# A change to a kernel

A Trainium2 kernel in raw Bass. Each change is traced through the code before it is run; then its result is given, and at the end why.

## The inputs

From the reference program:

~~~python
D_MODEL = 1024
BATCH = 1
SEQ = 512
DEPTH = 1
DEC_BATCH = 8
DEC_SEQ = 4
PAST_LEN = 2048
PAGE_SIZE = 128
HEAD_DIM = 64
D_ATT = D_MODEL
N_ATT_HEADS = D_ATT // HEAD_DIM
D_SSM = D_MODEL
N_SSM_HEADS = D_SSM // HEAD_DIM
N_SSM_GROUPS = 2
D_STATE = 128
CONV_WIDTH = 4
CONV_DIM = D_SSM + 2 * N_SSM_GROUPS * D_STATE
SSD_CHUNK = 128
D_MIX = D_ATT + D_SSM
DILATED_CONFIGS = ((128, 1), (512, 4), (2048, 16))
MAX_WINDOW = 2048
ATT_BLOCK = 128
PEER_HEADS = 8
PEER_NKEYS = 128
PEER_EXPERTS = PEER_NKEYS * PEER_NKEYS
PEER_TOPK = 16
PEER_DKEY = 256
PEER_BLOCK = 128
LN_EPS = 1e-5
RMS_EPS = 1e-5
ALPHA = (2 * DEPTH) ** 0.25
BETA = (8 * DEPTH) ** -0.25
Q_OFF = 0
K_OFF = D_ATT
V_OFF = 2 * D_ATT
Z_OFF = 3 * D_ATT
XBC_OFF = Z_OFF + D_SSM
DT_OFF = XBC_OFF + CONV_DIM
N_IN = DT_OFF + N_SSM_HEADS
kernel_name = 'hybrid_ssd_dilated_peer_step'
~~~

The reference program's inputs, by name, type and shape:

~~~text
x_prompt: float32 [1, 512, 1024]
x_sample: float32 [8, 4, 1024]
cache_k: float32 [1, 8, 2048, 16, 64]
cache_v: float32 [1, 8, 2048, 16, 64]
state_conv: float32 [1, 8, 3, 1536]
state_ssm: float32 [1, 8, 16, 64, 128]
w_in: float32 [1, 1024, 5648]
conv_w: float32 [1, 1536, 4]
conv_b: float32 [1, 1536]
dt_bias: float32 [1, 16]
a_log: float32 [1, 16]
d_skip: float32 [1, 16]
ssm_norm_g: float32 [1, 1024]
w_out: float32 [1, 2048, 1024]
ln1_g: float32 [1, 1024]
ln1_b: float32 [1, 1024]
peer_wq: float32 [1, 1024, 2048]
peer_keys: float32 [1, 2, 128, 128]
peer_u: float32 [1, 16384, 1024]
peer_v: float32 [1, 16384, 1024]
ln2_g: float32 [1, 1024]
ln2_b: float32 [1, 1024]
~~~

## The kernel

This version passes the check below. Parts that the changes do not touch are left out, as marked.

~~~python
import math
from contextlib import ExitStack
import numpy as np
import concourse.bass as bass
from concourse import mybir
F32 = mybir.dt.float32
U32 = mybir.dt.uint32
F32R = mybir.dt.float32r
I32 = mybir.dt.int32
ALU = mybir.AluOpType
ACT = mybir.ActivationFunctionType
AX = mybir.AxisListType
P = 128
D = 1024
DC = D // P
SEQ, NB, NT = 512, 8, 4
NS = NB * NT
TOK = SEQ + NS
HALF = TOK // 2
QT = SEQ // P
TILES = QT + 1
H, E = 16, 64
GR, N = 2, 128
# ... lines 24 to 34 left out
EPS = 1e-5
# ... lines 36 to 44 left out
def rows(i):
    return P if i < QT else NS
# ... lines 47 to 61 left out
def constants():
# ... lines 63 to 74 left out
    tri = (l <= i).astype(np.float32)
# ... lines 76 to 88 left out
    at, parts = {}, []
# ... lines 90 to 97 left out
class Steps:
    def __init__(self, sem):
        self.sem, self.base, self.n = sem, 0, 0
# ... lines 101 to 104 left out
    def wait(self, eng):
        eng.wait_ge(self.sem, self.base + self.n)
# ... lines 107 to 112 left out
def layer(nc, t):
    ctx = ExitStack()
    with ctx:
        def sem(name):
            return ctx.enter_context(nc.semaphore(name))
        KW = 256
# ... lines 119 to 133 left out
        def cut(at, *dims):
            n = int(np.prod(dims))
            assert at * KW + n <= 206 * KW, (at, dims)
            return shaped(arena[:, int(at * KW):int(at * KW) + n], dims)
# ... lines 138 to 142 left out
        def const(name):
            at, w = CONST_AT[name]
            return consts[:, at:at + w]
        ident, ones = const("ident"), const("ones")
        small = lambda at, *dims: cut(6.25 + at / KW, *dims)
        qk = cut(10, 16, TOK)
        vz = cut(44, TILES, 2 * D)
        mixT = cut(84, 16, TOK)
        xbc = cut(124, XF, 3 + TOK)
        xc = xbc[:, :, 3:]
# ... lines 153 to 160 left out
        nothing = overlay(67, TPAD - TOK)
# ... lines 162 to 166 left out
        vring = cut(101, 4, D)
        osb = cut(117, 2, P)
        sbias = cut(118, KEYS + 2 * NS - NT)
        qflat = [cut(121.75, 272), cut(122.8125, 272)]
        sdec, ptdec, ptnew = cut(153, KALL), cut(156.75, KB, P), cut(160.25, P)
        ksam = vz[NS:2 * NS, QT, 0:D]
        convw = small(0, XF, CW)
        convb = small(48, XF)
        dtb, alog, dskip = small(60, H), small(76, H), small(92, H)
        dt, dA = small(108, TILES, H), small(188, TILES, H)
# ... lines 177 to 184 stand in the diff
        bank = ctx.enter_context(nc.psum_tensor("bank", [P, 8, 512], F32))
        consts_in, dtw_in = sem("consts_in"), sem("dtw_in")
        x_in = [sem(f"x_in{s}") for s in range(2)]
        x_hi, x_lo, x_pad = sem("x_hi"), sem("x_lo"), sem("x_pad")
        w_raw = [sem(f"w_raw{s}") for s in range(4)]
# ... lines 190 to 193 left out
        zeroed = sem("zeroed")
        stored = sem("stored")
        dve_chain = Steps(sem("dve_chain"))
# ... lines 197 to 200 left out
        stores = [0]
        def store(eng, dst, src):
            eng.dma_start(dst, src).then_inc(stored, 16)
# ... lines 204 to 208 left out
        def copy_cache(sp, side, x):
# ... lines 210 to 212 left out
            sp.dma_start(cutout(t[dst], 0), cutout(t[src], NT * D)).then_inc(copied, 16)
# ... lines 214 to 233 left out
        def act_project(act):
            for c in range(DC):
                act.wait_ge(x_in[c // 4], 16)
                act.copy(xs[0][:, c, 0:TOK], xraw[:, c]).then_inc(x_hi, 1)
            act.wait_ge(dtw_in, 32)
            act.copy(dtw[0], dtw_raw).then_inc(x_hi, 1)
            def hi(x, s, free):
                act.wait_ge(w_raw[s], x * 16 + 16)
                act.wait_ge(*free)
                act.copy(ws[0][:, s], wraw[:, s]).then_inc(w_hi, 1)
# ... lines 244 to 255 left out
        def pool_project(pool):
# ... lines 257 to 259 left out
            for k in range(2):
                pool.tensor_copy(xs[k][:, :, TOK:], nothing.unsqueeze(1).to_broadcast([P, DC, TPAD - TOK])).then_inc(x_pad, 1)
            pool.memset(xbc[:, :, 0:3], 0.0).then_inc(zeroed, 1)
            pool.memset(dt, 0.0).then_inc(zeroed, 1)
            with pool.Fori(0, BLOCKS // 4) as x:
                for s in range(4):
                    pool.wait_ge(w_hi, x * 4 + (s + 1))
                    pool.tensor_tensor(ws[1][:, s], wraw[:, s], ws[0][:, s].bitcast(F32), ALU.subtract).then_inc(w_lo, 1)
# ... lines 268 to 326 left out
        after = {}
# ... lines 328 to 351 left out
            after["dA"] = step(dve.scalar_tensor_tensor(
                dA, dt, -1.0, negA.unsqueeze(1).to_broadcast([P, TILES, H]), ALU.mult, ALU.mult))
# ... lines 354 to 402 left out
        s_free, exp_done, scaled, turned, pt_kept, pv_done, att_kept = (
# ... lines 404 to 466 left out
            pe.wait_ge(dve_chain.sem, after["dA"])
# ... lines 468 to 566 left out
        def dve_attend(dve):
# ... lines 568 to 591 left out
            def dec_bias(b):
# ... lines 593 to 598 left out
                dve.scalar_tensor_tensor(sdec[:, KEYS:KALL], bank[:, 6, NEWK:NEWK + NS], E ** -0.5, sbias[:, own:own + NS],
                                         ALU.mult, ALU.add).then_inc(d_biased, 1)
                dve.wait_ge(d_biased, b + 1)
                dve.tensor_reduce(dmax, sdec, AX.X, ALU.max, negate=True).then_inc(d_max, 1)
            def dec_norm(b):
                dve.wait_ge(d_exp, b + 1)
                dve_chain(dve.reciprocal(drec, dden))
                dve_chain.wait(dve)
                dve.tensor_scalar(sdec, sdec, drec, None, ALU.mult).then_inc(d_scaled, 1)
# ... lines 608 to 612 left out
            def dec_keep(b):
                dve.wait_ge(d_back, b + 1)
                for r in range(2):
                    dve.tensor_copy(mixT[E * r:E * r + E, 0:DC, SEQ + b * NT:SEQ + (b + 1) * NT].rearrange("p (g c) n -> p g c n", g=2),
                                    by_chunk(bank[E * r:E * r + E, 5, 0:272], r)).then_inc(d_out, 1)
            dve.wait_ge(zeroed, 4)
# ... lines 619 to 638 left out
        def act_attend(act):
            def exp(n):
                k = (n % QT + 1) * P
                act.wait_ge(max_ready, n + 1)
                act.activation(sst[:, n % 3, 0:k], sst[:, n % 3, 0:k], ACT.Exp, bias=nmax[:, n % 4:n % 4 + 1],
                               accum_out=den[:, n % 4:n % 4 + 1]).then_inc(exp_done, 1)
            def keep(n):
# ... lines 646 to 649 left out
                act.copy(ptst[:, n % 2, 0:k], bank[:, 2 + n % 2, 0:k]).then_inc(pt_kept, 1)
            def out(h):
                r = slice(E * (h % 2), E * (h % 2) + E)
                act.wait_ge(pv_done, QT * (h + 1))
                act.copy(mixT[r, h // 2, 0:SEQ], bank[r, 4, :]).then_inc(att_kept, 1)
            def dec_exp(b):
                act.wait_ge(d_max, b + 1)
                act.activation(sdec, sdec, ACT.Exp, bias=dmax, accum_out=dden).then_inc(d_exp, 1)
            def dec_kept(b, second):
                act.wait_ge(d_turned, 2 * b + 1 + second)
                if not second:
                    if b:
                        act.wait_ge(d_pv, b)
                    act.copy(ptdec[:, 0:4], bank[:, 7, :].rearrange("p (k n) -> p k n", n=P)).then_inc(d_kept, 1)
                else:
                    act_chain(act.copy(ptdec[:, 4:KB], bank[:, 7, 0:(KB - 4) * P].rearrange("p (k n) -> p k n", n=P)))
                    act.copy(ptnew[0:NS], bank[0:NS, 7, 3 * P:4 * P]).then_inc(d_kept, 1)
            act.wait_ge(ks_turned, 1)
            act.copy(ksam.rearrange("p (b n) -> p b n", b=2), bank[0:NS, 5:7, :]).then_inc(ks_kept, 1)
            for n in range(ROUNDS):
# ... lines 670 to 676 left out
                if n >= 7 and (n - 7) % QT == 0:
                    out((n - 7) // QT)
                for b, at in sample_steps(n):
                    if at in (5, 6):
# ... lines 681 to 693 stand in the diff
                instruction.then_inc(self.sem, 1)
            def wait(self, eng, i, name):
# ... lines 696 to 728 stand in the diff
            return a[0:r].rearrange("p (h e) -> p h e", e=E)
        def two_banks(b, r):
            return bank[0:r, b:b + 2, :].rearrange("p b (h e) -> p (b h) e", e=E)
        def sp_ssd(sp):
            sp.wait_ge(d_out, D_DONE)
            sp.wait_ge(att_kept, H)
            sp.dma_start(normg, t["ssm_norm_g"]).then_inc(normg_in, 16)
            for b in range(2):
                sp.dma_start(h0[:, b], t["state_ssm"][b]).then_inc(h0_in[b], 16)
            for x in range(11, 16):
# ... lines 739 to 744 stand in the diff
            dve_ssd.wait(act, QT, f"hn{b}")
            act.dma_start(t["o_hs"][b], hn[:, b % 2]).then_inc(hn_stored[b % 2], 16)
        def pool_ssd_run(pool):
            pool.wait_ge(d_out, D_DONE)
# ... lines 749 to 772 stand in the diff
                mm = pe.transpose(bank[:, b0 + c // 4, (c % 4) * P:(c % 4) * P + rows(n)], yo[0:rows(n), c * P:(c + 1) * P],
                                  ident[0:rows(n), 0:rows(n)])
            return mm
        def pe_state(pe, b):
            pe.wait_ge(h0_in[b % 2], 16 * (b // 2 + 1))
            if b:
                dve_ssd.wait(pe, QT, f"hn{b - 1}")
            else:
                act_ssd.wait(pe, QT, "out_kept")
# ... lines 782 to 990 stand in the diff
        wring = [cut(44 + 4 * g, D) for g in range(7)] + [cut(32, D)]
        fsb = cut(14, D)
        h1 = cut(186, TILES, D)
        hh = overlay(169, DC, TOK, kind=F32R), overlay(142, DC, TOK, kind=F32R)
        xres, lng, lnb, hpre = cut(118, 2, D), cut(126, D), cut(130, D), cut(134, 2, D)
        bst6, mv = small(784, 2, 12), small(808, 2, 2)
# ... lines 997 to 1003 left out
        def layer_norm(dve, n, i, dst, work, g, b, product, loaded):
# ... lines 1005 to 1016 left out
            lnm["var", n] = step.base + step.n
            dve.wait_ge(ln_root, n + 1)
            step(dve.reciprocal(mv[0:r, s, 1:2], mv[0:r, s, 1:2]))
            step.wait(dve)
            step(dve.tensor_scalar(x, x, mv[0:r, s, 0:1], mv[0:r, s, 1:2], ALU.subtract, ALU.mult))
            step.wait(dve)
            step(dve.tensor_tensor(x, x, g[0:r], ALU.mult))
            step.wait(dve)
            step(dve.tensor_tensor(dst, x, b[0:r], ALU.add))
            lnm["out", n] = step.base + step.n
        def act_root(act, n, i):
# ... lines 1028 to 1035 stand in the diff
                    sp.wait_ge(mixed, 2)
                elif u >= 0:
                    sp.wait_ge(w_used, u + 1 if u < 15 else 15 + 4 * ((u - 16) // 4 + 1))
                sp.dma_start(wring[v % 8], t["w_out"][:, v % 16]).then_inc(w_in[v % 8], 16)
            def residual(n):
                i = ORDER[n]
# ... lines 1042 to 1053 stand in the diff
                weights(c + 8)
                b = c - 2 + 2
                if 2 <= b < NB:
                    pe_ssd.wait(sp, QT, f"state{b - 2}")
                    dve_ssd.wait(sp, QT, f"hd{b - 2}")
                    sp.dma_start(h0[:, b % 2], t["state_ssm"][b]).then_inc(h0_in[b % 2], 16)
            residual(2)
            residual(3)
            for c in range(24, 48):
                weights(c)
            residual(4)
        def pe_out(pe):
# ... lines 1066 to 1073 left out
            for c in range(16):
                if c == 8:
                    act_ssd.wait(pe, 2, "out_kept")
# ... lines 1077 to 1089 left out
            for c in range(16):
                if c == 0:
                    pe.wait_ge(ln_step.sem, lnm["sum", 0])
                if c == 8:
                    act_ssd.wait(pe, 3, "out_kept")
# ... lines 1095 to 1097 left out
                if c % 4 == 3:
                    if c == 3:
                        act_ssd.wait(pe, QT, "last_kept")
# ... lines 1101 to 1109 left out
            for c in range(16):
                if c == 0:
                    pe.wait_ge(ln_step.sem, lnm["sum", 1])
                    act_ssd.wait(pe, QT, "out_kept")
# ... lines 1114 to 1143 left out
        def dve_out(dve):
# ... lines 1145 to 1148 left out
            def norm(n):
# ... lines 1150 to 1154 left out
                b0 = 6 if i == QT else 2 * (i % 2)
# ... lines 1156 to 1845 left out
~~~

## The check

Each version is built for the chip and then run in the instruction-level simulator with its race detector on. The run must end, and the outputs must be finite and agree with the reference within bounds. A version can fail by a data race, a semaphore race, a deadlock, NaN or inf, wrong values, a read of memory that it has not written, or a refusal by the build. The simulator fills memory that was never written with NaN and refuses most reads of bytes that still belong to an earlier tile.

## Change 1, to the kernel above

~~~diff
--- before.py
+++ after.py
@@ -177,8 +177,7 @@
         tmpa, tmpb = small(268, TILES, H), small(348, TILES, H)
         nmax, den, rden = small(428, 4), small(432, 4), small(436, 4)
         negA = small(440, H)
-        eacs, wend, etot = small(456, H), small(472, H), small(488, H)
-        wsum = small(504, H)
+        eacs, wend, etot = small(0, TILES, H), small(348, TILES, H), small(456, QT, H)
         stat = small(520, 8)
         dmax, dden, drec = small(441 + 450, 1), small(442 + 450, 1), small(443 + 450, 1)
         dAm, decs = small(528, NB * H), small(656, NB * H)
@@ -681,13 +680,9 @@
                         dec_kept(b, at == 6)
             out(H - 1)
         class Events:
-            def __init__(self, sem, names):
-                self.sem, self.counts, n = sem, {}, 0
-                for i in range(TILES):
-                    for name in names(i):
-                        n += 1
-                        self.counts[i, name] = n
-                self.seen = 0
+            def __init__(self, sem, order):
+                self.sem, self.seen = sem, 0
+                self.counts = {event: n + 1 for n, event in enumerate(order)}
             def count_done(self, i, name, instruction):
                 self.seen += 1
                 assert self.counts[i, name] == self.seen, (i, name)
@@ -696,33 +691,46 @@
                 eng.wait_ge(self.sem, self.counts[i, name])
         heads4 = range(4)
         seqs = range(NB)
-        pe_ssd = Events(sem("pe_ssd"), lambda i:
-            ["x_turned", "sums", "cb", "seg0", "seg1"] + (["out_turned"] if 0 < i < QT else []) + (["inter"] if i < QT else []) +
-            ["y0", "seg2", "y1", "seg3", "y2", "y3"] + (["state"] if i < QT else ["out_turned"] + [f"state{b}" for b in seqs] + ["last_turned"]))
-        act_ssd = Events(sem("act_ssd"), lambda i:
-            ["x_kept", "b_kept", "eacs", "etot", "cb_kept"] + (["out_kept"] if 0 < i < QT else []) + ["wexp", "E0", "E1", "E2", "E3", "zsilu"] +
-            (["out_kept"] if i == QT else []) + ["sq0", "sq1", "root"] + (["last_kept"] if i == QT else []))
-        dve_ssd = Events(sem("dve_ssd"), lambda i:
-            ["wdiff", "xdt", "xw"] + (["bmask"] if i == QT else []) + ["M0", "M1", "M2", "M3"] +
-            (["xD", "y_add"] + [x for b in seqs for x in (f"hd{b}", f"hn{b}")] + ["t_inter"] if i == QT else ["hd", "hn", "t_inter", "y_add", "xD"]) +
-            ["y_full", "u", "var", "rstd", "n0", "n1"])
-        pool_ssd = Events(sem("pool_ssd"), lambda i: (["dam", "cmask0", "cmask1"] if i == QT else []) + ["X0", "X1", "X2", "X3"])
+        def order(*parts):
+            return [(i, name) for i, names in parts for name in names.split()]
+        def chunks(*parts):
+            return [event for i in range(QT) for event in order(*((i + ahead, names) for ahead, least, names in parts if i + ahead >= least))]
+        def fronts(names):
+            return order(*((i, names) for i in range(TILES)))
+        def by_seq(*names):
+            return " ".join(f"{name}{b}" for b in seqs for name in names)
+        pe_ssd = Events(sem("pe_ssd"), fronts("x_turned sums cb") + order((0, "seg0 seg1")) +
+            chunks((0, 0, "state y0 seg2 inter y1 seg3 y2"), (1, 0, "seg0"), (0, 0, "y3"), (1, 0, "seg1"), (0, 1, "out_turned")) +
+            order((QT, "y0 seg2 y1 seg3 y2 y3 out_turned " + by_seq("state") + " last_turned")))
+        act_ssd = Events(sem("act_ssd"), fronts("x_kept b_kept cb_kept eacs etot wexp") + order((0, "E0 E1")) +
+            chunks((0, 0, "E2"), (-1, 0, "sq0 sq1"), (0, 0, "E3 zsilu"), (-1, 0, "root"), (1, 0, "E0 E1"), (0, 1, "out_kept")) +
+            order((QT, "E2"), (QT - 1, "sq0 sq1"), (QT, "E3 zsilu"), (QT - 1, "root"), (QT, "out_kept sq0 sq1 root last_kept")))
+        dve_ssd = Events(sem("dve_ssd"), order((0, "wdiff"), (1, "wdiff"), (0, "xdt xw"), (2, "wdiff"), (3, "wdiff"), (4, "wdiff"), (0, "hd M0 M1")) +
+            [event for i in range(QT) for event in order(
+                (i, "hn"), (i - 1, "y_full u" if i else ""), (i, "M2 t_inter M3"), (i - 1, "var rstd n0 n1" if i else ""),
+                (i + 1, "xdt xw" + (" hd" if i + 1 < QT else " bmask")), (i, "xD"), (i + 1, "M0"), (i, "y_add"), (i + 1, "M1"))] +
+            order((QT - 1, "y_full u"), (QT, "M2 M3"), (QT - 1, "var rstd n0 n1"),
+                  (QT, "xD y_add " + by_seq("hd", "hn") + " t_inter y_full u var rstd n0 n1")))
+        pool_ssd = Events(sem("pool_ssd"), order((0, "X0 X1"), (QT, "dam cmask0 cmask1"), (0, "X2 X3")) +
+            order(*((i, "X0 X1 X2 X3") for i in range(1, TILES))))
+        SSD_STORES = 5 + 2 * NB
         normg_in = sem("normg_in")
         h0_in = [sem(f"h0_in{s}") for s in range(2)]
         hn_stored = [sem(f"hn_stored{s}") for s in range(2)]
-        xtok, btok = cut(10, D), cut(18, GR, N)
-        xdt, xw = cut(20, D), cut(24, D)
+        xtok = [cut(44 + 8 * i, D) for i in range(TILES)]
+        btok = [cut(118 + i, GR, N) for i in range(QT)] + [cut(18, GR, N)]
+        cbs = [cut(14 + i, GR, P) for i in range(QT)] + [cut(165, GR, P)]
+        xdt, xw = [cut(20, D), cut(187, D)], [cut(24, D), cut(191, D)]
         hT = cut(28, 2, D)
-        yb, yu = cut(36, D), cut(40, D)
+        yb, yu = [cut(36, D), cut(170, D)], cut(40, D)
         esb, xsb, msb = cut(153, 2, 4, P), cut(157, 2, 4, P), cut(161, 2, 4, P)
-        cbs = cut(165, GR, P)
-        normg, zs = cut(166, D), cut(170, D)
+        normg = cut(166, D)
         yo = cut(174, D)
         h0, hn = cut(179, 2, D), cut(187, 2, D)
         cm = cut(195, GR, NB, NS)
         bm = cut(197, NB, GR * N)
-        ssq = stat[:, 0:2]
-        rstd = stat[:, 2:4]
+        ssq = [stat[:, 0:2], stat[:, 4:6]]
+        rstd = [stat[:, 2:4], stat[:, 6:8]]
         def per_head(v, r, heads=H):
             return v.unsqueeze(2).to_broadcast([r, heads, E])
         def by_head(a, r):
@@ -739,6 +747,7 @@
                 copy_cache(sp, 0, x)
             for x in range(5):
                 copy_cache(sp, 1, x)
+            assert stores[0] == 16 * SSD_STORES
             dve_ssd.wait(sp, QT - 1, "hn")
             store(sp, t["o_hp"], hT[:, QT % 2])
         def act_store_states(act, b):
@@ -749,24 +758,27 @@
             pool.wait_ge(att_kept, H)
             pool.wait_ge(dve_chain.sem, after["dA"])
             pool.memset(hT[:, 0], 0.0).then_inc(zeroed, 1)
-            for i in range(TILES):
+            def decays(i, q):
                 r, sfx = rows(i), "" if i < QT else "_s"
-                if i == QT:
-                    pool_ssd.count_done(i, "dam", pool.tensor_tensor(
-                        dAm[0:r].rearrange("p (b h) -> p b h", h=H), dA[0:r, i].unsqueeze(1).to_broadcast([r, NB, H]),
-                        const("seqrow")[0:r].unsqueeze(2).to_broadcast([r, NB, H]), ALU.mult))
-                    for g in range(GR):
-                        pool_ssd.count_done(i, f"cmask{g}", pool.tensor_tensor(
-                            cm[:, g], xc[:, 10 + g, SEQ:].unsqueeze(1).to_broadcast([P, NB, NS]),
-                            const("seqcol").rearrange("p (b n) -> p b n", n=NS), ALU.mult))
+                if 4 * i + q >= 2:
+                    pe_ssd.wait(pool, *((i, f"seg{q - 2}") if q >= 2 else (i - 1, f"seg{q + 2}")))
+                pool_ssd.count_done(i, f"X{q}", pool.tensor_tensor(
+                    xsb[0:r, q % 2, :, 0:r], const("tri" + sfx)[0:r, 0:r].unsqueeze(1).to_broadcast([r, 4, r]),
+                    dA[0:r, i, 4 * q:4 * q + 4].unsqueeze(2).to_broadcast([r, 4, r]), ALU.mult))
+            decays(0, 0)
+            decays(0, 1)
+            pool_ssd.count_done(QT, "dam", pool.tensor_tensor(
+                dAm[0:NS].rearrange("p (b h) -> p b h", h=H), dA[0:NS, QT].unsqueeze(1).to_broadcast([NS, NB, H]),
+                const("seqrow")[0:NS].unsqueeze(2).to_broadcast([NS, NB, H]), ALU.mult))
+            for g in range(GR):
+                pool_ssd.count_done(QT, f"cmask{g}", pool.tensor_tensor(
+                    cm[:, g], xc[:, 10 + g, SEQ:].unsqueeze(1).to_broadcast([P, NB, NS]),
+                    const("seqcol").rearrange("p (b n) -> p b n", n=NS), ALU.mult))
+            decays(0, 2)
+            decays(0, 3)
+            for i in range(1, TILES):
                 for q in heads4:
-                    if q >= 2:
-                        pe_ssd.wait(pool, i, f"seg{q - 2}")
-                    elif i > 0:
-                        pe_ssd.wait(pool, i - 1, f"seg{q + 2}")
-                    pool_ssd.count_done(i, f"X{q}", pool.tensor_tensor(
-                        xsb[0:r, q % 2, :, 0:r], const("tri" + sfx)[0:r, 0:r].unsqueeze(1).to_broadcast([r, 4, r]),
-                        dA[0:r, i, 4 * q:4 * q + 4].unsqueeze(2).to_broadcast([r, 4, r]), ALU.mult))
+                    decays(i, q)
         def turn_out(pe, n, b0):
             dve_ssd.wait(pe, n, "n1")
             for c in range(8):
@@ -782,209 +794,301 @@
                 dve_ssd.wait(pe, QT, "y_add")
             for g in range(GR):
                 pe.matmul(bank[0:NS, 6 + g, :], cm[:, g, b], h0[:, b % 2, g * 512:(g + 1) * 512], start=(b == 0), stop=(b == NB - 1))
-                mm = pe.matmul(bank[:, 4 + g, :], bm[0:NS, b, g * N:(g + 1) * N], xw[0:NS, g * 512:(g + 1) * 512],
+                mm = pe.matmul(bank[:, 4 + g, :], bm[0:NS, b, g * N:(g + 1) * N], xw[0][0:NS, g * 512:(g + 1) * 512],
                                start=True, stop=True)
             pe_ssd.count_done(QT, f"state{b}", mm)
         def pe_ssd_run(pe):
             pe.wait_ge(d_out, D_DONE)
             pe.wait_ge(silu_done, XF + 1)
-            for i in range(TILES):
-                r, sfx, c0 = rows(i), "" if i < QT else "_s", i * P
-                def seg(q):
-                    pool_ssd.wait(pe, i, f"X{q}")
-                    if q >= 2:
-                        act_ssd.wait(pe, i, f"E{q - 2}")
-                    o = bank[0:r, 4 + q % 2, 0:4 * r].rearrange("p (h n) -> p h n", n=r)
-                    pe.matmul(o, ones[0:r, 0:r], xsb[0:r, q % 2, :, 0:r], start=True, stop=False)
-                    pe.matmul(o, const("ntri" + sfx)[0:r, 0:r], dA[0:r, i, 4 * q:4 * q + 4].unsqueeze(2).to_broadcast([r, 4, r]),
-                              start=False, stop=False)
-                    pe_ssd.count_done(i, f"seg{q}", pe.matmul(o, ident[0:r, 0:r],
-                                  const("hide" + sfx)[0:r, 0:r].unsqueeze(1).to_broadcast([r, 4, r]), start=False, stop=True))
-                def intra(q):
-                    dve_ssd.wait(pe, i, f"M{q}")
-                    for k in range(4):
-                        h = 4 * q + k
-                        mm = pe.matmul(bank[0:r, 6 + h // 8, (h % 8) * E:(h % 8 + 1) * E], msb[0:r, q % 2, k, 0:r],
-                                       xdt[0:r, h * E:(h + 1) * E], start=True, stop=True)
-                    pe_ssd.count_done(i, f"y{q}", mm)
-                if i:
-                    dve_ssd.wait(pe, i - 1, "y_add")
-                    act_ssd.wait(pe, i - 1, "cb_kept")
+            def front(i):
+                r, sfx, c0, b0 = rows(i), "" if i < QT else "_s", i * P, 4 * (i % 2)
+                if i >= 2:
+                    act_ssd.wait(pe, i - 2, "cb_kept")
                 for c in range(8):
-                    pe.transpose(bank[0:r, c // 4, (c % 4) * P:(c % 4 + 1) * P], xc[:, c, c0:c0 + r], ident)
+                    pe.transpose(bank[0:r, b0 + c // 4, (c % 4) * P:(c % 4 + 1) * P], xc[:, c, c0:c0 + r], ident)
                 for g in range(GR):
-                    mm = pe.transpose(bank[0:r, 2, g * N:(g + 1) * N], xc[:, 8 + g, c0:c0 + r], ident)
+                    mm = pe.transpose(bank[0:r, b0 + 2, g * N:(g + 1) * N], xc[:, 8 + g, c0:c0 + r], ident)
                 pe_ssd.count_done(i, "x_turned", mm)
+                s = i * 2 * H
                 if i == 0:
                     pe.wait_ge(dve_chain.sem, after["dA"])
-                pe.matmul(bank[0:r, 3, 0:H], const("tri" + sfx)[0:r, 0:r], dA[0:r, i], start=True, stop=True)
+                pe.matmul(bank[0:r, 3, s:s + H], const("tri" + sfx)[0:r, 0:r], dA[0:r, i], start=True, stop=True)
                 end = ones if i < QT else const("same_s")
-                mm = pe.matmul(bank[0:r, 3, H:2 * H], end[0:r, 0:r], dA[0:r, i], start=True, stop=True)
+                mm = pe.matmul(bank[0:r, 3, s + H:s + 2 * H], end[0:r, 0:r], dA[0:r, i], start=True, stop=True)
                 if i == QT:
                     pool_ssd.wait(pe, i, "dam")
-                    mm = pe.matmul(bank[:, 3, 2 * H:2 * H + NB * H], ones[0:r, :], dAm[0:r], start=True, stop=True)
+                    mm = pe.matmul(bank[:, 3, s + 2 * H:s + 2 * H + NB * H], ones[0:r, :], dAm[0:r], start=True, stop=True)
                 pe_ssd.count_done(i, "sums", mm)
-                act_ssd.wait(pe, i, "b_kept")
                 for g in range(GR):
-                    mm = pe.matmul(bank[0:r, 2, g * r:(g + 1) * r], xc[:, 8 + g, c0:c0 + r], xc[:, 10 + g, c0:c0 + r],
+                    mm = pe.matmul(bank[0:r, b0 + 2, GR * N + g * r:GR * N + (g + 1) * r], xc[:, 8 + g, c0:c0 + r], xc[:, 10 + g, c0:c0 + r],
                                    start=True, stop=True)
                 pe_ssd.count_done(i, "cb", mm)
-                seg(0)
-                seg(1)
-                act_ssd.wait(pe, i, "x_kept")
-                if 0 < i < QT:
+            def seg(i, q):
+                r, sfx = rows(i), "" if i < QT else "_s"
+                pool_ssd.wait(pe, i, f"X{q}")
+                if 4 * i + q < 2:
+                    act_ssd.wait(pe, QT - 1, "x_kept")
+                else:
+                    act_ssd.wait(pe, *((i, f"E{q - 2}") if q >= 2 else (i - 1, f"E{q + 2}")))
+                o = bank[0:r, 4 + q % 2, 0:4 * r].rearrange("p (h n) -> p h n", n=r)
+                pe.matmul(o, ones[0:r, 0:r], xsb[0:r, q % 2, :, 0:r], start=True, stop=False)
+                pe.matmul(o, const("ntri" + sfx)[0:r, 0:r], dA[0:r, i, 4 * q:4 * q + 4].unsqueeze(2).to_broadcast([r, 4, r]),
+                          start=False, stop=False)
+                pe_ssd.count_done(i, f"seg{q}", pe.matmul(o, ident[0:r, 0:r],
+                              const("hide" + sfx)[0:r, 0:r].unsqueeze(1).to_broadcast([r, 4, r]), start=False, stop=True))
+            def intra(i, q):
+                r = rows(i)
+                if q == 0:
+                    if i:
+                        dve_ssd.wait(pe, i - 1, "y_add")
+                    else:
+                        act_ssd.wait(pe, QT - 1, "cb_kept")
+                dve_ssd.wait(pe, i, f"M{q}")
+                for k in range(4):
+                    h = 4 * q + k
+                    mm = pe.matmul(bank[0:r, 6 + h // 8, (h % 8) * E:(h % 8 + 1) * E], msb[0:r, q % 2, k, 0:r],
+                                   xdt[i % 2][0:r, h * E:(h + 1) * E], start=True, stop=True)
+                pe_ssd.count_done(i, f"y{q}", mm)
+            def state(i):
+                if i:
+                    dve_ssd.wait(pe, i - 1, "hn")
+                else:
+                    act_ssd.wait(pe, QT, "etot")
+                    dve_ssd.wait(pe, QT, "wdiff")
+                dve_ssd.wait(pe, i, "xw")
+                for g in range(GR):
+                    mm = pe.matmul(bank[:, 2 + g, :], btok[i][:, g], xw[i % 2][:, g * 512:(g + 1) * 512], start=True, stop=True)
+                pe_ssd.count_done(i, "state", mm)
+            def inter(i):
+                if i:
+                    dve_ssd.wait(pe, i - 1, "hn")
+                    dve_ssd.wait(pe, i - 1, "t_inter")
+                else:
+                    pe.wait_ge(zeroed, 5)
+                if i >= 2:
+                    act_ssd.wait(pe, i - 1, "out_kept")
+                for g in range(GR):
+                    mm = pe.matmul(bank[:, g, :], xc[:, 10 + g, i * P:(i + 1) * P], hT[:, i % 2, g * 512:(g + 1) * 512], start=True, stop=True)
+                pe_ssd.count_done(i, "inter", mm)
+            for i in range(TILES):
+                front(i)
+            seg(0, 0)
+            seg(0, 1)
+            for i in range(QT):
+                state(i)
+                intra(i, 0)
+                seg(i, 2)
+                inter(i)
+                intra(i, 1)
+                seg(i, 3)
+                intra(i, 2)
+                seg(i + 1, 0)
+                intra(i, 3)
+                seg(i + 1, 1)
+                if i:
+                    dve_ssd.wait(pe, i, "t_inter")
                     pe_ssd.count_done(i, "out_turned", turn_out(pe, i - 1, 0))
-                    act_ssd.wait(pe, i, "out_kept")
-                if i < QT:
-                    if i == 0:
-                        pe.wait_ge(zeroed, 5)
-                    else:
-                        dve_ssd.wait(pe, i - 1, "hn")
-                    for g in range(GR):
-                        mm = pe.matmul(bank[:, g, :], xc[:, 10 + g, c0:c0 + r], hT[:, i % 2, g * 512:(g + 1) * 512], start=True, stop=True)
-                    pe_ssd.count_done(i, "inter", mm)
-                intra(0)
-                seg(2)
-                intra(1)
-                seg(3)
-                intra(2)
-                intra(3)
-                if i < QT:
-                    act_ssd.wait(pe, i, "E3")
-                    for g in range(GR):
-                        mm = pe.matmul(bank[:, 4 + g, :], btok[:, g], xw[:, g * 512:(g + 1) * 512], start=True, stop=True)
-                    pe_ssd.count_done(i, "state", mm)
+            intra(QT, 0)
+            seg(QT, 2)
+            intra(QT, 1)
+            seg(QT, 3)
+            intra(QT, 2)
+            intra(QT, 3)
+            dve_ssd.wait(pe, QT - 1, "hn")
+            act_ssd.wait(pe, QT - 1, "out_kept")
         def keep_out(act, i, n, name, b0):
             act_ssd.count_done(i, name, act.copy(
                 mixT[:, 8:16, n * P:n * P + rows(n)].rearrange("p (b c) n -> p b c n", b=2),
                 bank[:, b0:b0 + 2, :].rearrange("p b (c n) -> p b c n", n=P)[:, :, :, 0:rows(n)]))
         def act_ssd_run(act):
             act.wait_ge(d_out, D_DONE)
+            act.wait_ge(stored, 16 * SSD_STORES)
+            def weights(i):
+                r = rows(i)
+                dve_ssd.wait(act, i, "wdiff")
+                act_ssd.count_done(i, "wexp", act.activation(wend[0:r, i], wend[0:r, i], ACT.Exp))
+            def front(i):
+                r, b0, s = rows(i), 4 * (i % 2), i * 2 * H
+                pe_ssd.wait(act, i, "x_turned")
+                act_ssd.count_done(i, "x_kept", act.copy(xtok[i][0:r].rearrange("p (b n) -> p b n", b=2), bank[0:r, b0:b0 + 2, :]))
+                act_ssd.count_done(i, "b_kept", act.copy(btok[i][0:r], bank[0:r, b0 + 2, 0:GR * N].rearrange("p (g n) -> p g n", n=N)))
+                pe_ssd.wait(act, i, "cb")
+                act_ssd.count_done(i, "cb_kept", act.copy(
+                    cbs[i][0:r, :, 0:r], bank[0:r, b0 + 2, GR * N:GR * N + GR * r].rearrange("p (g n) -> p g n", n=r)))
+                act_ssd.count_done(i, "eacs", act.activation(eacs[0:r, i], bank[0:r, 3, s:s + H], ACT.Exp))
+                if i < QT:
+                    act_ssd.count_done(i, "etot", act.activation(etot[:, i], bank[:, 3, s + H:s + 2 * H], ACT.Exp))
+                else:
+                    act_ssd.count_done(i, "etot", act.activation(decs, bank[:, 3, s + 2 * H:s + 2 * H + NB * H], ACT.Exp))
+                weights(i)
+            def decay(i, q):
+                r = rows(i)
+                pe_ssd.wait(act, i, f"seg{q}")
+                if 4 * i + q >= 2:
+                    dve_ssd.wait(act, *((i, f"M{q - 2}") if q >= 2 else (i - 1, f"M{q + 2}")))
+                act_ssd.count_done(i, f"E{q}", act.activation(
+                    esb[0:r, q % 2, :, 0:r], bank[0:r, 4 + q % 2, 0:4 * r].rearrange("p (h n) -> p h n", n=r), ACT.Exp))
+            def squares(i):
+                r, p = rows(i), i % 2
+                dve_ssd.wait(act, i, "u")
+                for g in range(GR):
+                    act_ssd.count_done(i, f"sq{g}", act.activation(yu[0:r, g * 512:(g + 1) * 512], yb[p][0:r, g * 512:(g + 1) * 512], ACT.Square,
+                                                               accum_out=ssq[p][0:r, g:g + 1]))
+            def silu_z(i):
+                z = vz[0:rows(i), i, D:2 * D]
+                act_ssd.count_done(i, "zsilu", act.activation(z, z, ACT.Silu))
+            def root(i):
+                r, p = rows(i), i % 2
+                dve_ssd.wait(act, i, "var")
+                act_ssd.count_done(i, "root", act.activation(rstd[p][0:r], rstd[p][0:r], ACT.Sqrt))
             for i in range(TILES):
-                r = rows(i)
-                pe_ssd.wait(act, i, "x_turned")
+                front(i)
+            decay(0, 0)
+            decay(0, 1)
+            for i in range(QT):
+                decay(i, 2)
                 if i:
-                    dve_ssd.wait(act, i - 1, "xD")
-                    pe_ssd.wait(act, i - 1, "state")
-                act_ssd.count_done(i, "x_kept", act.copy(xtok[0:r].rearrange("p (b n) -> p b n", b=2), bank[0:r, 0:2, :]))
-                act_ssd.count_done(i, "b_kept", act.copy(btok[0:r], bank[0:r, 2, 0:GR * N].rearrange("p (g n) -> p g n", n=N)))
-                pe_ssd.wait(act, i, "sums")
-                act_ssd.count_done(i, "eacs", act.activation(eacs[0:r], bank[0:r, 3, 0:H], ACT.Exp))
-                if i < QT:
-                    act_ssd.count_done(i, "etot", act.activation(etot, bank[:, 3, H:2 * H], ACT.Exp))
-                else:
-                    act_ssd.count_done(i, "etot", act.activation(decs, bank[:, 3, 2 * H:2 * H + NB * H], ACT.Exp))
-                pe_ssd.wait(act, i, "cb")
-                act_ssd.count_done(i, "cb_kept", act.copy(cbs[0:r, :, 0:r], bank[0:r, 2, 0:GR * r].rearrange("p (g n) -> p g n", n=r)))
-                if 0 < i < QT:
+                    squares(i - 1)
+                decay(i, 3)
+                silu_z(i)
+                if i:
+                    root(i - 1)
+                decay(i + 1, 0)
+                decay(i + 1, 1)
+                if i:
                     pe_ssd.wait(act, i, "out_turned")
                     keep_out(act, i, i - 1, "out_kept", 0)
-                dve_ssd.wait(act, i, "wdiff")
-                act_ssd.count_done(i, "wexp", act.activation(wend[0:r], wsum[0:r], ACT.Exp))
-                for q in heads4:
-                    pe_ssd.wait(act, i, f"seg{q}")
-                    if q >= 2:
-                        dve_ssd.wait(act, i, f"M{q - 2}")
-                    act_ssd.count_done(i, f"E{q}", act.activation(
-                        esb[0:r, q % 2, :, 0:r], bank[0:r, 4 + q % 2, 0:4 * r].rearrange("p (h n) -> p h n", n=r), ACT.Exp))
-                act_ssd.count_done(i, "zsilu", act.activation(zs[0:r], vz[0:r, i, D:2 * D], ACT.Silu))
-                if i == QT:
-                    pe_ssd.wait(act, i, "out_turned")
-                    keep_out(act, i, i - 1, "out_kept", 4)
-                    for b in seqs:
-                        act_store_states(act, b)
-                dve_ssd.wait(act, i, "u")
-                for g in range(GR):
-                    act_ssd.count_done(i, f"sq{g}", act.activation(yu[0:r, g * 512:(g + 1) * 512], yb[0:r, g * 512:(g + 1) * 512], ACT.Square,
-                                                               accum_out=ssq[0:r, g:g + 1]))
-                dve_ssd.wait(act, i, "var")
-                act_ssd.count_done(i, "root", act.activation(rstd[0:r], rstd[0:r], ACT.Sqrt))
-                if i == QT:
-                    pe_ssd.wait(act, i, "last_turned")
-                    keep_out(act, i, QT, "last_kept", 4)
+            decay(QT, 2)
+            squares(QT - 1)
+            decay(QT, 3)
+            silu_z(QT)
+            root(QT - 1)
+            pe_ssd.wait(act, QT, "out_turned")
+            keep_out(act, QT, QT - 1, "out_kept", 4)
+            for b in seqs:
+                act_store_states(act, b)
+            squares(QT)
+            root(QT)
+            pe_ssd.wait(act, QT, "last_turned")
+            keep_out(act, QT, QT, "last_kept", 4)
         def dve_ssd_run(dve):
             dve.wait_ge(normg_in, 16)
             dve.wait_ge(consts_in, 96)
-            for i in range(TILES):
-                r = rows(i)
+            def differ(i):
+                r, s = rows(i), i * 2 * H
                 pe_ssd.wait(dve, i, "sums")
-                act_ssd.wait(dve, i, "etot")
-                dve_chain(dve.tensor_copy(tmpa[0:r, 0], bank[0:r, 3, 0:H]))
+                dve_chain(dve.tensor_copy(tmpa[0:r, i], bank[0:r, 3, s:s + H]))
                 dve_chain.wait(dve)
-                if i:
-                    act_ssd.wait(dve, i - 1, "wexp")
-                dve_ssd.count_done(i, "wdiff", dve.tensor_tensor(wsum[0:r], bank[0:r, 3, H:2 * H], tmpa[0:r, 0], ALU.subtract))
+                dve_ssd.count_done(i, "wdiff", dve.tensor_tensor(wend[0:r, i], bank[0:r, 3, s + H:s + 2 * H], tmpa[0:r, i], ALU.subtract))
+            def inputs(i):
+                r, p = rows(i), i % 2
                 act_ssd.wait(dve, i, "x_kept")
-                dve_ssd.count_done(i, "xdt", dve.tensor_tensor(by_head(xdt, r), by_head(xtok, r), per_head(dt[0:r, i], r), ALU.mult))
+                dve_ssd.count_done(i, "xdt", dve.tensor_tensor(by_head(xdt[p], r), by_head(xtok[i], r), per_head(dt[0:r, i], r), ALU.mult))
                 act_ssd.wait(dve, i, "wexp")
                 dve_ssd.wait(dve, i, "xdt")
-                dve_ssd.count_done(i, "xw", dve.tensor_tensor(by_head(xw, r), by_head(xdt, r), per_head(wend[0:r], r), ALU.mult))
-                if i == QT:
-                    dve_ssd.count_done(i, "bmask", dve.tensor_tensor(
-                        bm[0:r], btok[0:r].rearrange("p g n -> p (g n)").unsqueeze(1).to_broadcast([r, NB, GR * N]),
-                        const("seqrow")[0:r].unsqueeze(2).to_broadcast([r, NB, GR * N]), ALU.mult))
+                dve_ssd.count_done(i, "xw", dve.tensor_tensor(by_head(xw[p], r), by_head(xdt[p], r), per_head(wend[0:r, i], r), ALU.mult))
+            def masks(i, q):
+                r = rows(i)
+                act_ssd.wait(dve, i, f"E{q}")
                 act_ssd.wait(dve, i, "cb_kept")
-                for q in heads4:
-                    act_ssd.wait(dve, i, f"E{q}")
-                    if q >= 2:
-                        pe_ssd.wait(dve, i, f"y{q - 2}")
-                    elif i:
-                        pe_ssd.wait(dve, i - 1, f"y{q + 2}")
-                    dve_ssd.count_done(i, f"M{q}", dve.tensor_tensor(
-                        msb[0:r, q % 2, :, 0:r], esb[0:r, q % 2, :, 0:r], cbs[0:r, q // 2, 0:r].unsqueeze(1).to_broadcast([r, 4, r]), ALU.mult))
-                if i < QT:
-                    if i == 0:
-                        dve.wait_ge(zeroed, 5)
-                    else:
-                        dve_ssd.wait(dve, i - 1, "hn")
-                        pe_ssd.wait(dve, i - 1, "inter")
-                    dve_ssd.count_done(i, "hd", dve.tensor_tensor(by_head(hT[:, (i + 1) % 2], P), by_head(hT[:, i % 2], P), per_head(etot, P), ALU.mult))
-                    pe_ssd.wait(dve, i, "state")
-                    dve_ssd.wait(dve, i, "hd")
-                    dve_ssd.count_done(i, "hn", dve.tensor_tensor(by_head(hT[:, (i + 1) % 2], P), by_head(hT[:, (i + 1) % 2], P), two_banks(4, P), ALU.add))
-                def skip():
-                    dve_ssd.count_done(i, "xD", dve.tensor_tensor(by_head(yu, r), by_head(xtok, r), per_head(dskip[0:r], r), ALU.mult))
-                def inter(b0):
-                    dve_ssd.count_done(i, "t_inter", dve.tensor_tensor(by_head(yb, r), two_banks(b0, r), per_head(eacs[0:r], r), ALU.mult))
-                    dve_ssd.wait(dve, i, "t_inter")
+                if 4 * i + q >= 2:
+                    pe_ssd.wait(dve, *((i, f"y{q - 2}") if q >= 2 else (i - 1, f"y{q + 2}")))
+                dve_ssd.count_done(i, f"M{q}", dve.tensor_tensor(
+                    msb[0:r, q % 2, :, 0:r], esb[0:r, q % 2, :, 0:r], cbs[i][0:r, q // 2, 0:r].unsqueeze(1).to_broadcast([r, 4, r]), ALU.mult))
+            def decayed(i):
+                act_ssd.wait(dve, i, "etot")
                 if i:
-                    act_ssd.wait(dve, i - 1, "sq1")
-                if i == QT:
-                    skip()
-                    dve_ssd.wait(dve, i, "xD")
-                    pe_ssd.wait(dve, i, "y3")
-                    dve_ssd.count_done(i, "y_add", dve.tensor_tensor(by_head(yu, r), by_head(yu, r), two_banks(6, r), ALU.add))
-                    for b in seqs:
-                        dve.wait_ge(h0_in[b % 2], 16 * (b // 2 + 1))
-                        if b >= 2:
-                            dve.wait_ge(hn_stored[b % 2], 16 * (b // 2))
-                        dve_ssd.count_done(i, f"hd{b}", dve.tensor_tensor(by_head(hn[:, b % 2], P), by_head(h0[:, b % 2], P),
-                                                                      per_head(decs[:, b * H:(b + 1) * H], P), ALU.mult))
-                        pe_ssd.wait(dve, i, f"state{b}")
-                        dve_ssd.wait(dve, i, f"hd{b}")
-                        dve_ssd.count_done(i, f"hn{b}", dve.tensor_tensor(by_head(hn[:, b % 2], P), by_head(hn[:, b % 2], P), two_banks(4, P), ALU.add))
-                    inter(6)
+                    dve_ssd.wait(dve, i - 1, "hn")
+                    pe_ssd.wait(dve, i - 1, "inter")
                 else:
-                    pe_ssd.wait(dve, i, "inter")
-                    inter(0)
-                    pe_ssd.wait(dve, i, "y3")
-                    dve_ssd.count_done(i, "y_add", dve.tensor_tensor(by_head(yb, r), by_head(yb, r), two_banks(6, r), ALU.add))
-                    skip()
-                    dve_ssd.wait(dve, i, "xD")
-                dve_ssd.count_done(i, "y_full", dve.tensor_tensor(yb[0:r], yb[0:r], yu[0:r], ALU.add))
+                    dve.wait_ge(zeroed, 5)
+                dve_ssd.count_done(i, "hd", dve.tensor_tensor(by_head(hT[:, (i + 1) % 2], P), by_head(hT[:, i % 2], P), per_head(etot[:, i], P), ALU.mult))
+            def new_state(i):
+                pe_ssd.wait(dve, i, "state")
+                dve_ssd.wait(dve, i, "hd")
+                dve_ssd.count_done(i, "hn", dve.tensor_tensor(by_head(hT[:, (i + 1) % 2], P), by_head(hT[:, (i + 1) % 2], P), two_banks(2, P), ALU.add))
+            def skip(i):
+                r = rows(i)
+                dve_ssd.wait(dve, i, "xdt")
+                dve_ssd.count_done(i, "xD", dve.tensor_tensor(by_head(xtok[i], r), by_head(xtok[i], r), per_head(dskip[0:r], r), ALU.mult))
+            def carried(i, b0):
+                r = rows(i)
+                act_ssd.wait(dve, i, "eacs")
+                dve_ssd.count_done(i, "t_inter", dve.tensor_tensor(by_head(yb[i % 2], r), two_banks(b0, r), per_head(eacs[0:r, i], r), ALU.mult))
+            def gated(i):
+                r, p = rows(i), i % 2
+                dve_ssd.wait(dve, i, "y_add" if i < QT else "t_inter")
+                dve_ssd.wait(dve, i, "xD" if i < QT else "y_add")
+                dve_ssd.count_done(i, "y_full", dve.tensor_tensor(yb[p][0:r], yb[p][0:r], xtok[i][0:r], ALU.add))
                 dve_ssd.wait(dve, i, "y_full")
                 act_ssd.wait(dve, i, "zsilu")
-                dve_ssd.count_done(i, "u", dve.tensor_tensor(yb[0:r], yb[0:r], zs[0:r], ALU.mult))
+                dve_ssd.count_done(i, "u", dve.tensor_tensor(yb[p][0:r], yb[p][0:r], vz[0:r, i, D:2 * D], ALU.mult))
+            def normed(i):
+                r, p = rows(i), i % 2
                 act_ssd.wait(dve, i, "sq1")
-                dve_ssd.count_done(i, "var", dve.tensor_scalar(rstd[0:r], ssq[0:r], 1.0 / 512, EPS, ALU.mult, ALU.add))
+                dve_ssd.count_done(i, "var", dve.tensor_scalar(rstd[p][0:r], ssq[p][0:r], 1.0 / 512, EPS, ALU.mult, ALU.add))
                 act_ssd.wait(dve, i, "root")
-                dve_ssd.count_done(i, "rstd", dve.reciprocal(rstd[0:r], rstd[0:r]))
+                dve_ssd.count_done(i, "rstd", dve.reciprocal(rstd[p][0:r], rstd[p][0:r]))
                 dve_ssd.wait(dve, i, "rstd")
                 if i:
-                    act_ssd.wait(dve, i, "out_kept")
+                    pe_ssd.wait(dve, i, "out_turned")
                 for g in range(GR):
                     c = slice(g * 512, (g + 1) * 512)
-                    dve_ssd.count_done(i, f"n{g}", dve.scalar_tensor_tensor(yo[0:r, c], yb[0:r, c], rstd[0:r, g:g + 1], normg[0:r, c], ALU.mult, ALU.mult))
+                    dve_ssd.count_done(i, f"n{g}", dve.scalar_tensor_tensor(yo[0:r, c], yb[p][0:r, c], rstd[p][0:r, g:g + 1], normg[0:r, c], ALU.mult, ALU.mult))
+            differ(0)
+            differ(1)
+            inputs(0)
+            differ(2)
+            differ(3)
+            differ(4)
+            decayed(0)
+            masks(0, 0)
+            masks(0, 1)
+            for i in range(QT):
+                r = rows(i)
+                new_state(i)
+                if i:
+                    gated(i - 1)
+                masks(i, 2)
+                pe_ssd.wait(dve, i, "inter")
+                carried(i, 0)
+                masks(i, 3)
+                if i:
+                    normed(i - 1)
+                inputs(i + 1)
+                if i + 1 < QT:
+                    decayed(i + 1)
+                else:
+                    act_ssd.wait(dve, QT, "b_kept")
+                    dve_ssd.count_done(QT, "bmask", dve.tensor_tensor(
+                        bm[0:NS], btok[QT][0:NS].rearrange("p g n -> p (g n)").unsqueeze(1).to_broadcast([NS, NB, GR * N]),
+                        const("seqrow")[0:NS].unsqueeze(2).to_broadcast([NS, NB, GR * N]), ALU.mult))
+                skip(i)
+                masks(i + 1, 0)
+                pe_ssd.wait(dve, i, "y3")
+                dve_ssd.wait(dve, i, "t_inter")
+                dve_ssd.count_done(i, "y_add", dve.tensor_tensor(by_head(yb[i % 2], r), by_head(yb[i % 2], r), two_banks(6, r), ALU.add))
+                masks(i + 1, 1)
+            gated(QT - 1)
+            masks(QT, 2)
+            masks(QT, 3)
+            normed(QT - 1)
+            skip(QT)
+            dve_ssd.wait(dve, QT, "xD")
+            pe_ssd.wait(dve, QT, "y3")
+            dve_ssd.count_done(QT, "y_add", dve.tensor_tensor(by_head(xtok[QT], NS), by_head(xtok[QT], NS), two_banks(6, NS), ALU.add))
+            for b in seqs:
+                dve.wait_ge(h0_in[b % 2], 16 * (b // 2 + 1))
+                if b >= 2:
+                    dve.wait_ge(hn_stored[b % 2], 16 * (b // 2))
+                dve_ssd.count_done(QT, f"hd{b}", dve.tensor_tensor(by_head(hn[:, b % 2], P), by_head(h0[:, b % 2], P),
+                                                              per_head(decs[:, b * H:(b + 1) * H], P), ALU.mult))
+                pe_ssd.wait(dve, QT, f"state{b}")
+                dve_ssd.wait(dve, QT, f"hd{b}")
+                dve_ssd.count_done(QT, f"hn{b}", dve.tensor_tensor(by_head(hn[:, b % 2], P), by_head(hn[:, b % 2], P), two_banks(4, P), ALU.add))
+            carried(QT, 6)
+            gated(QT)
+            normed(QT)
         def sp_dump5(sp):
             for s in range(2):
                 sp.wait_ge(hn_stored[s], 16 * (NB // 2))
@@ -1028,8 +1132,6 @@
             act.wait_ge(ln_step.sem, lnm["var", n])
             act.activation(mv[0:rows(i), n % 2, 1:2], mv[0:rows(i), n % 2, 1:2], ACT.Sqrt).then_inc(ln_root, 1)
         def sp_out(sp):
-            act_ssd.wait(sp, QT - 1, "zsilu")
-            pe_ssd.wait(sp, QT - 1, "inter")
             def weights(v):
                 u = v - 8
                 if u == 15:
@@ -1042,12 +1144,20 @@
                 if n >= 2:
                     sp.wait_ge(ln_step.sem, lnm["sum", n - 2])
                 sp.dma_start(xres[0:rows(i), n % 2], t["x"][i * P:i * P + rows(i)]).then_inc(xres_in[n % 2], 16)
-            for v in range(8):
-                weights(v)
-            pe_ssd.wait(sp, QT, "cb")
+            for i in range(3):
+                dve_ssd.wait(sp, i, "y_full")
+                weights(2 * i)
+                dve_ssd.wait(sp, i, "u")
+                weights(2 * i + 1)
+            pe_ssd.wait(sp, QT - 1, "inter")
+            dve_ssd.wait(sp, QT - 1, "hd")
+            weights(7)
+            pe_ssd.wait(sp, QT - 1, "state")
             pool_ssd.wait(sp, QT, "cmask1")
             sp.dma_start(lng, t["ln1_g"]).then_inc(ln_in, 16)
             sp.dma_start(lnb, t["ln1_b"]).then_inc(ln_in, 16)
+            dve_ssd.wait(sp, QT - 1, "y_full")
+            weights(6)
             residual(0)
             residual(1)
             for c in range(16):
~~~

### Trace

1. The diff in order.
 - Smalls: `eacs` goes to 0, `wend` to 348 and `etot` to 456, each per tile; `wsum` goes.
 - `Events` takes an explicit order, and four lists are rewritten.
 - `xtok`, `btok`, `cbs` become per tile; `xdt`, `xw`, `yb`, `ssq`, `rstd` get two copies; `zs` goes.
 - `sp_ssd` asserts the store count and ACT waits on `stored`. Pool gets `decays`.
 - PE runs all `front(i)` first (banks 0-2 or 4-6, sums in bank 3), `state` moves to banks 2-3, and chunks are pipelined.
 - ACT and DVE are reordered to match. `sp_out` loads `w_out` slots earlier.

2. Small space. `eacs` is 5*16 = 80 words at 0..80, over convw (0..48), convb (48..60), dtb (60..76) and the start of alog (76..92). `dskip` at 92 is untouched. The first `eacs` write follows "cb" of tile 0, after `pe.wait_ge(silu_done, XF + 1)` and after["dA"], so conv and dt work should be over; those readers are left out. `etot` fills 456..520, where `stat` starts. `wend` lies on `tmpb` (348..428); wdiff follows "sums", hence dA.

3. Large space, 256 words a unit. `xtok[i]` at 44+8i is the V half of `vz[:, i]`; the z half at 48+8i stays. ACT writes it after its own `out(H-1)`, which waited for every pv_done, and after d_out. `act.wait_ge(stored, 16 * SSD_STORES)` guards the V stores; the counting inside `store` is partly left out, so the assert cannot be evaluated. `btok` 118..122 lies on `sbias`/`qflat`, finished by d_out. `cbs` 14..18 and `btok[4]` 18..19 lie in old `qk`. `xdt[1]` 187..191 and `xw[1]` 191..195 lie on `hn`; hd0 comes after DVE waits y3 of QT, so every use of copy 1 (tiles 1 and 3) is over. `yb[1]` takes the place of `zs`. `bm` ends at 205, under 206.

4. Do the lists match emission? PE, middle trip i=1: state1 y0 seg2 inter y1 seg3 y2, seg0 of tile 2, y3, seg1 of tile 2, out_turned1: equal. ACT i=1: E2, sq of 0, E3, zsilu, root of 0, E0 E1 of 2, out_kept1: equal. DVE head: wdiff 0 1, xdt xw of 0, wdiff 2 3 4, hd, M0 M1: equal; its loop and tail match too. Pool matches. The `count_done` assert holds.

5. Deadlock? PE's front(2) needs cb_kept0; ACT reaches it unaided and then waits wdiff0, which DVE issues first. inputs(0) on DVE needs wexp0, already free. front(4) needs "dam", which Pool issues before X2 waits for seg0. state(0) needs wdiff of QT, issued before hd. In the loop M0 of tile i+1 needs E0, needing seg0 after y2, needing M2, issued earlier. n0 of tile 1 needs out_turned1, which needs n1 of tile 0 and t_inter1, both earlier on DVE. The chain drains through QT without a cycle.

6. Double buffers. t_inter(i+2) overwrites `yb[p]` after normed(i) on the same engine, and normed waits sq1, so ACT has read. inputs(i+2) overwrites `xdt[p]` after y_add(i) waited y3, and `xw[p]` after hn(i) waited state. Same-engine reads of fresh data in `gated` and `new_state` wait on `dve_ssd`: gated on y_add and xD, new_state on hd. Clean.

7. Early weight loads. Slots 0,2,4 are xtok 0,1,2, freed by y_full; slots 1,3,5 are z of 0,1,2, freed by u. Slot 7 at 32..36 is `hT[:, 1]`, last read by inter3 and hd3, both waited. Slot 6 waits y_full of QT-1. `lng`/`lnb` reach x channels of `xbc`, whose transposes precede "state" of QT-1. Residual slots cover btok, last read by that state for tiles 0-3. No fault.

8. PSUM bank 3. Every tile puts sums there, `s = i * 2 * H`: tile 0 in columns 0..32, tile 1 in 32..64. After "sums" of 0, DVE runs `tensor_copy(tmpa[0:r, i], bank[0:r, 3, s:s + H])`, while ACT reads `bank[0:r, 3, s:s + H]` for eacs after "cb". The old DVE line `act_ssd.wait(dve, i, "etot")` before the copy is deleted; it had put ACT's two reads of this bank first. What orders the two readers now? DVE waits only sums; ACT's eacs waits only cb and earlier ACT work. Nothing does.

9. PE against those readers: front(1) waits for nothing of ACT or DVE (`if i >= 2`), so its matmul into bank 3, columns 32..64, is unordered with DVE's reads of columns 0..32. Even front(2) waits only cb_kept0, which ACT issues before eacs0 and etot0. The bytes differ, but bank and quadrants are the same. The Trainium skill's PSUM page states that two engines in one bank and quadrant at once collide, reads against reads and disjoint columns included.

10. Bank b0+2 is the same case. B is transposed into columns 0..256, then `cb` is written to 256 onward with the former `act_ssd.wait(pe, i, "b_kept")` removed. ACT's b_kept copy reads columns 0..256 after x_turned, while PE can write cb in the same bank. Only distinct columns separate them.

11. Bank 4, where bytes do overlap. front(1) transposes x into `bank[0:r, 4 ...]`. The last attention read of that bank is ACT's `out(H - 1)`: `act.copy(mixT[r, h // 2, 0:SEQ], bank[r, 4, :])`, incrementing att_kept to H. PE's printed waits before front(1) are d_out, silu_done and dA. d_out depends on decode steps that ACT issues inside its loop, before `out(H-1)`, so it does not cover that copy. Formerly the first bank-4 write was seg0, behind Pool's X0, and Pool waits att_kept. Now Pool stands only before `seg`, after the fronts. Does silu_done close it? Its increments are left out; no printed line puts one after `out(H-1)`.

12. Other operands: `state` in banks 2-3 waits etot and wdiff of QT, clearing bank 3; cb_kept precedes etot on ACT, clearing bank 2. seg in banks 4-5 waits x_kept of QT-1, intra in 6-7 waits cb_kept of QT-1. Pool touches only SBUF. DVE ops take at most one PSUM input.

13. Weighing. SBUF reuse, event orders and progress hold. The exposed places are the merged front's PSUM traffic: bank 3 with PE, ACT and DVE unordered, bank b0+2 with cb against the B copy, and bank 4 against the last attention copy. The removed etot and b_kept waits gave that order. The forecast is a data race of the bank-conflict kind. The doubt is whether disjoint columns are flagged, and whether an unseen silu increment orders bank 4.

Verdict before the run: it fails with a data race (chance of passing: 42 in 100).

### Result

The version failed with a data race.

~~~text
PsumBankConflict: PSUM bank conflict (core 0): Activation READ(bank) and the earlier PE WRITE(bank) both use PSUM bank 4, partitions 64-95, and nothing orders them: the earlier instruction is PE instruction #3487 and engine Activation is only synchronized with PE instructions through #3472.
Prior Instruction I-10389 :  PE Matmult out=[dt.float32@bank_set+2048:[[4096, 128], [1, 128]]] in=[dt.float32@arena_set+32:[[52736, 128], [1, 128]], dt.float32@arena_set+31875:[[52736, 128], [1, 128]]] start_tensor_calc=True stop_tensor_calc=True is_transpose=True tile_size=(128, 128) tile_position=(0, 0) 
Current Instruction I-5532 : ACT TensorCopy wait:S[pv_done]>=64 out=[dt.float32@arena_set+3400416:[[52736, 64], [1, 512]]] in=[dt.float32@bank_set+264192:[[4096, 64], [1, 512]]]  update:S[att_kept]++1
~~~

## Trying a fix

Step 11: `front(1)`'s transpose into bank 4 is PE's earlier write (#3487), and the `pv_done` >= 64 copy is ACT's last `out`. PE must wait `att_kept` H. Steps 8 to 10 need orders too: `b_kept` before sums and cb, `etot` before DVE's copy.

~~~diff
--- before.py
+++ after.py
@@ -800,4 +800,5 @@
         def pe_ssd_run(pe):
             pe.wait_ge(d_out, D_DONE)
+            pe.wait_ge(att_kept, H)
             pe.wait_ge(silu_done, XF + 1)
             def front(i):
@@ -810,4 +811,5 @@
                     mm = pe.transpose(bank[0:r, b0 + 2, g * N:(g + 1) * N], xc[:, 8 + g, c0:c0 + r], ident)
                 pe_ssd.count_done(i, "x_turned", mm)
+                act_ssd.wait(pe, i, "b_kept")
                 s = i * 2 * H
                 if i == 0:
@@ -978,4 +980,5 @@
                 r, s = rows(i), i * 2 * H
                 pe_ssd.wait(dve, i, "sums")
+                act_ssd.wait(dve, i, "etot")
                 dve_chain(dve.tensor_copy(tmpa[0:r, i], bank[0:r, 3, s:s + H]))
                 dve_chain.wait(dve)
~~~

ACT's last `out` needs only earlier PE work, so the `att_kept` wait can end. `b_kept` of tile i follows `wexp` of tile i-1, which follows `wdiff`, so PE's next sums come after both readers of bank 3, and cb after the B copy. `etot` puts DVE behind ACT. Each wait points back along the tiles, so no cycle appears, and no event is added. The risk is a hidden race in the reused SBUF or in left-out lines. Chance of passing: 77 in 100.

The patched version passed the check.

The pass confirms that the patched version orders the `out` copy against `front(1)`; it was not run on a chip. It cures the fault. The "must" in "PE must wait `att_kept` H" is too strong: ACT reaches `b_kept` of tile 0 after `out(H - 1)`, so that wait alone would order `front(1)`. The early `att_kept` wait also gives up overlap of `front(0)` with the last copy. The bank 3 and cb waits were not tested alone.

## Why change 1 failed

The deciding rule is the Trainium skill's PSUM page: two engines in one bank and quadrant at once collide. Before the change, this phase first wrote bank 4 in `seg(0)`. That write stood behind Pool's X0, and Pool waits `att_kept` first; it also stood behind PE's wait on `b_kept` of tile 0, which ACT issues after `out(H - 1)`. If the two met on a chip, the run would end with `PSUM_COLLISION`, status 1004. Here even the bytes overlap, so head 15's attention output could also be replaced by transposed x (not run).

The trace in hindsight. The forecast before the run was right. Step 11 decided it, though steps 8 to 10 come first.

Step 11's "Now Pool stands only before `seg`" is false: `front(4)` also has `pool_ssd.wait(pe, i, "dam")`, too late to help `front(1)`.

Step 13's "The removed etot and b_kept waits gave that order" is incomplete for bank 4: the `b_kept` wait did give that order, but so did Pool's `att_kept` wait through X0, and the `etot` wait had no part in it. The sentence is false for PE against the readers of bank 3: there the order came from PE finishing one tile before the next, through its waits on `M0` to `M3`, `y_add` and `cb_kept` of the tile before.

Step 11 left open whether `silu_done` orders bank 4; the message settles that it does not. Step 2's old readers and step 3's store count stay unseen.

Whether the checker flags the two readers of step 8 and the disjoint columns of steps 9 and 10 is not settled by the runs: the message names bank 4, and the patched version added waits for all of these places at once.

To carry over. When a change moves a PSUM write to another bank, or ahead of a wait that stood before it, find the other engines' accesses to the same bank and quadrant, those of the previous phase included, and check that a chain of waits, directly or through another engine, orders each of them against the write.
